# A change to a kernel

A Trainium2 kernel in raw Bass. Each change is traced through the code before it is run; then its result is given, and at the end why.

## The inputs

From the reference program:

~~~python
D_MODEL = 1024
BATCH = 1
SEQ = 128
DEPTH = 1
DEC_BATCH = 1
DEC_SEQ = 512
PAST_LEN = 128
GRID_W = 64
HEAD_DIM = 64
N_Q_HEADS = 8
N_KV_HEADS = 2
GQA_GROUP = N_Q_HEADS // N_KV_HEADS
D_ATTN = N_Q_HEADS * HEAD_DIM
D_KV = N_KV_HEADS * HEAD_DIM
RWKV_HEAD = 64
N_RWKV_HEADS = 8
D_RWKV = N_RWKV_HEADS * RWKV_HEAD
DECAY_LORA = 32
AAA_LORA = 32
GATE_LORA = 96
D_RWKV_IN = 3 * D_RWKV + 2 * DECAY_LORA + 2 * AAA_LORA + GATE_LORA
D_IN = D_ATTN + 2 * D_KV + D_RWKV_IN
D_MIX = D_ATTN + D_RWKV
RWKV_SPLITS = [D_RWKV, 2 * D_RWKV, 3 * D_RWKV, 3 * D_RWKV + 2 * DECAY_LORA, 3 * D_RWKV + 2 * DECAY_LORA + 2 * AAA_LORA]
N_GROUPS = 4
EXPERTS_PER_GROUP = 4
N_EXPERTS = N_GROUPS * EXPERTS_PER_GROUP
TOP_K_FINE = 2
D_EXPERT = 512
Q_BLOCK = 128
ROPE_THETA = 10000.0
NORM_EPS = 1e-6
GN_EPS = 64e-5
DECAY_SCALE = 0.6065306597
kernel_name = 'hymba_gqa_rwkv7_hmoe_diffusion_step'
~~~

The reference program's inputs, by name, type and shape:

~~~text
x_prompt: float32 [1, 128, 1024]
x_sample: float32 [1, 512, 1024]
cache_k: float32 [1, 1, 128, 2, 64]
cache_v: float32 [1, 1, 128, 2, 64]
state_rwkv: float32 [1, 1, 2, 8, 64, 64]
c: float32 [1, 1024]
c_ctx: float32 [1024]
w_mod: float32 [1, 1024, 6144]
b_mod: float32 [1, 6144]
norm1_g: float32 [1, 1024]
norm2_g: float32 [1, 1024]
w_in: float32 [1, 1024, 2528]
mu_shift: float32 [1, 2, 1760]
q_norm_g: float32 [1, 64]
k_norm_g: float32 [1, 64]
w0: float32 [1, 2, 512]
w_lora_up: float32 [1, 2, 32, 512]
a0: float32 [1, 2, 512]
a_lora_up: float32 [1, 2, 32, 512]
g_lora_up: float32 [1, 96, 512]
k_k: float32 [1, 512]
k_a: float32 [1, 512]
r_k: float32 [1, 8, 64]
ln_x_g: float32 [1, 512]
ln_x_b: float32 [1, 512]
w_out: float32 [1, 1024, 1024]
router_c: float32 [1, 1024, 4]
router_c_b: float32 [1, 4]
router_f: float32 [1, 1024, 16]
router_f_b: float32 [1, 16]
exp_gate: float32 [1, 16, 1024, 512]
exp_up: float32 [1, 16, 1024, 512]
exp_down: float32 [1, 16, 512, 1024]
~~~

## The kernel

This version passes the check below. Parts that the changes do not touch are left out, as marked.

~~~python
from contextlib import ExitStack
import numpy as np
import concourse.bass as bass
from concourse import mybir
F32 = mybir.dt.float32
I32 = mybir.dt.int32
ACT = mybir.ActivationFunctionType
ALU = mybir.AluOpType
AX = mybir.AxisListType
P = 128
D = 1024
KT = D // P
T_CTX, T_LAT = 128, 512
T = T_CTX + T_LAT
NTT = T // P
# ... lines 16 to 21 left out
D_RWKV = 512
NC4 = D_RWKV // P
LORA_IN = 128
GATE_LORA = 96
NET = 14
C = 64
NCH = T // C
DS = 0.6065306597
NG, EPG, NE = 4, 4, 16
FE = 512
QROWS = 32
CAPQ = (4, 3, 5, 2, 2, 4, 2, 2, 4, 3, 3, 3, 3, 4, 2, 2)
FIXED = (1, 0)
RANK_OF = (14, 15, 0, 8, 9, 1, 10, 11, 2, 4, 5, 6, 7, 3, 12, 13)
NR = sum(CAPQ) // 4
NOV = 12
SPARE_ROW = NE * T
# ... lines 39 to 44 left out
    at = 0
# ... lines 46 to 108 left out
class Chain:
    def __init__(self, eng, sem):
        self.eng, self.sem, self.n = eng, sem, 0
    def __call__(self, ins):
        self.n += 1
        ins.then_inc(self.sem, 1)
        self.eng.wait_ge(self.sem, self.n)
def build(nc, x_prompt, x_sample, cache_k, cache_v, state_rwkv, c, c_ctx, w_mod, b_mod, norm1_g, norm2_g, w_in,
# ... lines 117 to 120 left out
    with ctx:
        phase_sems = []
        def sem(name):
            one = nc.alloc_semaphore(name)
            phase_sems.append(one)
            return one
        top = [0]
        arena = ctx.enter_context(nc.sbuf_tensor("arena", [P, 53000], F32))
        ps = ctx.enter_context(nc.psum_tensor("ps", [P, 8, 512], F32))
        def view(at, *shape):
            n = int(np.prod(shape))
            assert at + n <= 53000, (at, n)
            v = arena[:, at:at + n]
            if len(shape) == 1:
                return v
            names = "abcdef"[:len(shape)]
            return v.rearrange("p (%s) -> p %s" % (" ".join(names), " ".join(names)), **dict(zip(names, shape)))
# ... lines 138 to 142 left out
        def cst(name, *shape):
            a, n = _CONST[name]
            v = const[:, a:a + n]
            if len(shape) < 2:
                return v
            names = "abcdef"[:len(shape)]
            return v.rearrange("p (%s) -> p %s" % (" ".join(names), " ".join(names)), **dict(zip(names, shape)))
# ... lines 150 to 161 left out
        LORA_AT = top[0]
        lora_w = take(D_RWKV)
        take(D_RWKV)
        lora_a = take(D_RWKV)
# ... lines 166 to 180 left out
        CB = top[0]
# ... lines 182 to 187 left out
        xg_d = nc.dram_tensor("gathered_tokens", (SPARE_ROW + P, D), F32, kind="Internal").ap()
        yg_d = nc.dram_tensor("expert_outputs", ((NR + NOV) * P, D), F32, kind="Internal").ap()
        mod_d = nc.dram_tensor("mod_scratch", (2, 4 * D), F32, kind="Internal").ap()
        MIX_SUMS_END = R + 4 * T + T + PAST + 8 * NC4 * T + 2 * NTT * D_RWKV + 24 * P + T + 120
        at = R
        xs = view(at, NTT, D); at += NTT * D
        shift1 = view(at, 2, D); gain1 = view(at + 2 * D, 2, D); at += 4 * D
        ring = view(at, 3, KT, 512); at += 3 * KT * 512
        hT = view(at, KT, T); at += KT * T
        htmp = view(at, 2, D); at += 2 * D
        raw = view(at, 2, T + 4); at += 2 * (T + 4)
        cond = view(at, 2, 2, KT); at += 4 * KT
        modrow = view(at, 2, 512); at += 1024
# ... lines 201 to 206 stand in the diff
        order1 = [(("mod", 0), 0), (("mod", 1), 1), (("mod", 2), 2), (("mod", 3), 0), (("qkv", 0), 1), (("qkv", 1), 2),
                  (("rw", 3), 0), (("rw", 0), 1), (("mod2", 0), 2), (("mod2", 1), 0), (("rw", 1), 2), (("mod2", 2), 0),
# ... lines 209 to 225 left out
        ld_const, ld_const2, ld_small, ld_ring0, ld_ring1, ld_ring2 = (
            sem(n) for n in ("ld_const", "ld_const2", "ld_small", "ld_ring0", "ld_ring1", "ld_ring2"))
# ... lines 228 to 243 left out
        at = max(at, MIX_SUMS_END)
# ... lines 245 to 247 left out
        lora_in, gate_in = rws[:, 12, :], rws[:, 13, :]
        lw_in = view(CB + NET * T + NCH * NC4 * C, T)
        ksq = view(R + NTT * D + 640, NC4, T)
        rk40 = view(LORA_AT + 3 * D_RWKV, P)
        ksq_ok, n_mm, n_ok, nstd_ok, rec_ok, tanh_ok, ones_row = (sem(n) for n in (
# ... lines 253 to 265 left out
        small = [
# ... lines 267 to 283 left out
        with nc.Block() as block:
            @block.sync
            def _(sp):
                for n, (what, slot) in enumerate(order1):
                    src, w = chunk_of(what)
                    if held_by[what]:
# ... lines 290 to 292 left out
                        elif kind == "qkv":
                            sp.wait_ge(qkv_mm, 2 * NTT)
                        elif kind == "rw":
                            sp.wait_ge(rw_mm, 2 + 4 * ((j + 1) % 4))
                        else:
                            sp.wait_ge(mod2_mm, j + 1)
                    sp.dma_start(ring[:, slot, :, 0:w], src).then_inc(ld_ring[slot], 16)
# ... lines 300 to 305 stand in the diff
                sp.wait_ge(qn_ok, 1)
# ... lines 307 to 315 left out
            @block.gpsimd
# ... lines 317 to 329 stand in the diff
                            "(j n) -> j n", n=512)).then_inc(ld_brow[g], 16)
# ... lines 331 to 336 left out
            def _(act):
# ... lines 338 to 345 left out
                def mod_copy(j):
# ... lines 347 to 349 left out
                    act.activation(modrow[:, j % 2, :], ps[:, j, :], ACT.Copy).then_inc(mod_cp, 1)
# ... lines 351 to 358 left out
                for j in range(2):
                    mod_copy(2 + j)
                    for cc in range(2):
                        act.wait_ge(bc_mm, 4 + 2 * j + cc + 1)
                        act.activation(shift1[:, cc, 512 * j:512 * (j + 1)], ps[:, 4 + 2 * j + cc, :], ACT.Copy).then_inc(bc_ok, 1)
                def h_turned(tt):
                    act.wait_ge(hT_mm, tt + 1)
                    b = 2 * (tt % 2)
                    act.activation(hT[:, :, tt * P:(tt + 1) * P],
                                   ps[:, b:b + 2, :].rearrange("p b (k t) -> p (b k) t", t=P), ACT.Copy).then_inc(hT_ok, 1)
                def q_out(tt):
                    act.wait_ge(qkv_mm, 2 * tt + 1)
                    act.activation(qk[:, tt, 0:512], ps[:, 4 + 2 * (tt % 2), :], ACT.Copy).then_inc(q_ok, 1)
# ... lines 372 to 384 left out
                def qk_turned(tt):
                    act.wait_ge(tq_mm, tt + 1)
                    if tt == 0:
                        act.activation(kT[:, T:T + PAST], ps[:, 6, P:2 * P], ACT.Copy)
# ... lines 389 to 395 stand in the diff
                    u = n % 2
# ... lines 397 to 401 left out
                    act.activation(raw[0:m, u, 1:129], ps[0:m, 2 + u, 0:T_CTX], ACT.Copy)
                    act.activation(raw[0:m, u, 130:642], ps[0:m, u, :], ACT.Copy)
                    act.activation(rws[0:m, e, 0:T_CTX], ps[0:m, 2 + u, 0:T_CTX], ACT.Copy, scale=mu_c0[0:m, e:e + 1])
                    act.activation(rws[0:m, e, T_CTX:], ps[0:m, u, :], ACT.Copy, scale=mu_c0[0:m, e:e + 1]).then_inc(raw_ok, 1)
                    if 1 <= n <= NTT:
                        qk_turned(n - 1)
                    if n in COPY_AT:
                        g = COPY_AT[n]
                        act.wait_ge(mod2_mm, 4 * g + 4)
                        act.activation(modrow[:, g, :], ps[:, 4 + g, :], ACT.Copy).then_inc(mod2_cp, 1)
                    if n == 7:
                        act.wait_ge(qn_ok, NTT)
# ... lines 414 to 421 stand in the diff
                        for c4 in range(NC4):
# ... lines 423 to 427 left out
            def _(dve):
# ... lines 429 to 446 left out
                def scaled(tt):
# ... lines 448 to 450 left out
                    dve.tensor_scalar(ssq[:, one], ssq[:, one], 1.0 / D, EPS, ALU.mult, ALU.add).then_inc(var_ok, 1)
# ... lines 452 to 473 left out
                        kv_out(tt - 2)
# ... lines 475 to 481 stand in the diff
                        ins = dve.tensor_tensor(mu_c0[0:m, lo:hi], mu_c0[0:m, lo:hi], mu[0:m, z, lo:hi], ALU.subtract)
                        ch(ins) if z == 0 or lo == 0 else ins.then_inc(mu_ready, 1)
# ... lines 484 to 486 left out
                ch(dve.tensor_reduce(hss.rearrange("p a b -> p (a b)"), sq.rearrange("p a (h d) -> p (a h) d", d=HD), AX.X, ALU.add))
# ... lines 488 to 490 left out
                def turned_heads(tt):
# ... lines 492 to 495 left out
                    ch(dve.tensor_tensor(r1, qk[:, tt, :].rearrange("p (h d) -> p h d", d=HD),
                                         hrs[:, tt, :].unsqueeze(2).to_broadcast([P, 10, HD]), ALU.mult))
                    if tt == 0:
                        for g in range(2):
                            dve.tensor_tensor(q_out[:, g], r1[:, 4 * g:4 * g + 4], gq.unsqueeze(1).to_broadcast([P, 4, HD]), ALU.mult)
                        dve.tensor_tensor(xh[:, 8:10], r1[:, 8:10], gk.unsqueeze(1).to_broadcast([P, 2, HD]), ALU.mult).then_inc(qn_ok, 1)
# ... lines 502 to 510 left out
                    for k in range(4):
                        ins = dve.tensor_tensor(o4[:, :, k, :], x4[:, :, k ^ 1, :],
# ... lines 513 to 519 left out
                for n, e in enumerate(E_ORDER):
                    m = P if e < NET - 1 else GATE_LORA
                    dve.wait_ge(raw_ok, n + 1)
                    r_, o = raw[0:m, n % 2, :], rws[0:m, e, :]
                    for k, off in ((0, 0), (1, 2)):
                        for (a, b), base in (((0, T_CTX), 0), ((T_CTX, T), T_CTX + 1)):
                            ins = dve.scalar_tensor_tensor(o[:, a:b], r_[:, base + off:base + off + b - a],
                                                           mu[0:m, k, e:e + 1], o[:, a:b], ALU.mult, ALU.add)
                            if k == 1 and a:
                                ins.then_inc(shift_ok, 1)
# ... lines 530 to 533 left out
                    if n == NTT:
                        for z in range(2):
                            dve.memset(lw_in[64 * z + 32:64 * z + 33, :], 1.0).then_inc(ones_row, 1)
# ... lines 537 to 555 left out
            def _(pe):
# ... lines 557 to 622 left out
                    mm.then_inc(n_mm, 1)
                def turn_heads(tt):
# ... lines 625 to 631 stand in the diff
                    pe.wait_ge(qn_ok, tt + 1)
                    pe.transpose(ps[:, 6, 0:P], qn[:, tt, 512:640], ident)
# ... lines 634 to 636 left out
                for n, e in enumerate(E_ORDER):
# ... lines 638 to 655 left out
                    for J in MOD2_AT.get(n, ()):
                        mod2(J)
        CHM = R + 4 * T + T + PAST
        chm = view(CHM, 2, NCH, NC4, 4, C)
        at = CHM + 8 * NC4 * T
        sigT = view(at, 2, NTT, D_RWKV)
        prob_c, probT_c = view(at, 2, 4, P), view(at + 8 * P, 2, 4, P); at += 2 * NTT * D_RWKV
        probT = view(at, 2, 2, 6, P); at += 2 * 2 * 6 * P
# ... lines 664 to 671 stand in the diff
        A_, R_, B_, K_ = range(4)
        def side_of(z, j):
# ... lines 674 to 680 stand in the diff
             "wl_mm", "sigw_ok", "al_mm", "siga_ok", "kf_ok", "cs_mm", "exps_ok", "bk_ok", "a_ok", "ops_done", "st_bo"))
        (xs_mm, cmax_ok, cexp_ok, cnorm_ok, ct_mm, ct_ok, cpv_mm, s_mm, max_ok, exp_ok, inv_ok, pt_mm, pt_ok, pv_mm, ev_ok, at_ok,
# ... lines 683 to 688 left out
        NP2 = len(PAIRS2)
# ... lines 690 to 693 left out
        def score_banks(g):
            return ps[:, 2 * g:2 * g + 2, :].rearrange("p b n -> p (b n)")[:, 0:640]
# ... lines 696 to 702 stand in the diff
            return NP2 - 1 if (i, g) == (NP2 - 1, 1) else i - 1 if g == 0 else -1
        def divisors(i):
            return probT[:, (i + 1) % 2, 0, 5] if i + 1 < NP2 else probT[:, i % 2, 1, 5]
# ... lines 706 to 712 left out
        STEPS = NCH
        NHEAD = 2 * NC4
        def chunk_at(z, s):
            f, n = (0, N_CTX) if s < N_CTX else (N_CTX, NCH - N_CTX)
# ... lines 717 to 722 left out
        def diagonal(v):
            return v.rearrange("p (b x) -> p b x", b=2)[:, :, 0:512].rearrange("p b (i j) -> p b i j", i=16)[:, :, :, 0:16]
# ... lines 725 to 736 left out
        def diag_out(act, to, banks, e0):
            return act.activation(to.rearrange("q c (p m) -> q p m c", p=2)[:, :, 4 * e0:4 * e0 + 8, :],
                                  ps[:, banks, 0:256].rearrange("q p (m c) -> q p m c", m=8), ACT.Copy, scale=-1.0)
        def solve(dve, ch, lo, hi):
            O = diagonal(Of)
            for i in range(lo, hi):
                pr = prod[:, :, 0:i, 0:i]
                column = Msf.rearrange("p (b x) -> p b x", b=2)[:, :, i:32 * i:32]
                ch(dve.tensor_tensor(pr, column.unsqueeze(2).to_broadcast([P, 2, i, i]),
                                     O[:, :, 0:i, 0:i].rearrange("p b j c -> p b c j"), ALU.mult))
                ch(dve.tensor_reduce(O[:, :, i, 0:i], pr, AX.X, ALU.add))
        MX0, MS0, OF0, PROD0 = (CB + n for n in (0, 1024, 2080, 3136))
        SOLVE_END = CB + 3648
        assert SOLVE_END <= CB + 8 * T
        Mx, Msf, Of, prod = view(MX0, 32, 32), view(MS0, 2 * 528), view(OF0, 2 * 528), view(PROD0, 2, 16, 16)
        EARLY = 11
        first_mm, first_out, ld_mask = sem("first_diag_mm"), sem("first_diag_ok"), sem("ld_mask")
        ROUND = ((0, 1, 2), (3, 4))
        PV = 6
# ... lines 756 to 773 stand in the diff
            @block.tensor
# ... lines 775 to 781 stand in the diff
                    for z in range(2):
                        r_ = slice(64 * z, 64 * z + 33)
                        pe.matmul(ps[:, 4 + 2 * (tt % 2) + z, :], lw_in[r_, tt * P:(tt + 1) * P], lora_w[r_, :], start=True, stop=True).then_inc(wl_mm, 1)
# ... lines 785 to 790 left out
                def bonus_sums(c4):
                    pe.wait_ge(rk_ok, c4 + 1)
                    if c4:
                        pe.wait_ge(bo_ok, c4)
                    for hf in range(2):
                        mm = pe.matmul(ps[:, 2 + hf, 0:T // 2], blockones, t_rk[c4 % 2][:, hf * T // 2:(hf + 1) * T // 2], start=True, stop=True)
                    mm.then_inc(bo_mm, 1)
                def spread_norm(c4):
# ... lines 799 to 801 left out
                    else:
                        pe.wait_ge(kk_ok, c4)
                    for tt in range(NTT):
                        mm = pe.matmul(ps[:, tt // 4, (tt % 4) * P:(tt % 4 + 1) * P], bsel[32 * c4:32 * c4 + 32, tt],
                                       rk40[32 * c4:32 * c4 + 32, :], start=True, stop=True)
# ... lines 807 to 821 stand in the diff
                                mm.then_inc(al_mm, 1)
                def running_sums(n, p):
                    c4, z = n // 2, 1 - n % 2
                    if n + p == 0:
                        pe.wait_ge(siga_ok, 2 * NC4)
                    else:
                        pe.wait_ge(exps_ok, 2 * n + p)
                    for i, tt in enumerate(ROUND[p]):
                        mm = pe.matmul(ps[:, 7, i * P:(i + 1) * P], sigT[:, z, tt, c4 * P:(c4 + 1) * P], upto[:, z], start=True, stop=True)
                    mm.then_inc(cs_mm, 1)
                def scores(i):
                    L, j = PAIRS2[i]
# ... lines 834 to 841 stand in the diff
                    for g in range(2):
                        pe.matmul(ps[:, 2 * g + 1, 0:PAST], group(qT, g)[:, j, tok], group(kT, g)[:, T:T + PAST],
                                  start=True, stop=True).then_inc(s_mm, 1)
                def ctx_scores(g):
                    if g == 0:
                        pe.wait_ge(exps_ok, 4 * NC4)
                    else:
                        pe.wait_ge(cexp_ok, 4)
                    for j in range(4):
                        mm = pe.matmul(ps[:, 7, j * P:(j + 1) * P], group(qT, g)[:, j, 0:P], group(kT, g)[:, 0:P], start=True, stop=True)
                    mm.then_inc(xs_mm, 1)
                def turn(i, g):
# ... lines 854 to 857 left out
                    else:
                        pe.wait_ge(siga_ok, 2 * NC4)
# ... lines 860 to 886 left out
                    spread_norm(c4)
# ... lines 888 to 910 stand in the diff
                pe.wait_ge(pt_ok, 2 * NP2)
# ... lines 912 to 915 left out
                values(NP2 - 1)
# ... lines 917 to 922 left out
            def _(act):
                def decays(k):
                    act.wait_ge(wl_mm, k + 1)
                    act.activation(sigT[:, k % 2, k // 2, :], ps[:, 4 + k % 4, :], ACT.Sigmoid).then_inc(sigw_ok, 1)
                def values_turned(tt):
                    act.wait_ge(vt_mm, tt + 1)
                    act.activation(vt[:, tt].rearrange("q p j n -> q j p n"), ps[:, tt % 2, :].rearrange("q (j p n) -> q j p n", j=NC4, p=2),
                                   ACT.Copy).then_inc(vt_ok, 1)
                def rates(c4):
                    for z in range(2):
                        act.wait_ge(al_mm, 2 * c4 + z + 1)
                        act.activation(part(z, B_, c4).rearrange("p (b c) t -> p b c t", b=2),
                                       two_banks(rate_bank(c4, z)).rearrange("p b (c t) -> p b c t", t=C), ACT.Sigmoid, bias=a0v[:, z, c4:c4 + 1]).then_inc(siga_ok, 1)
                def key_factors(c4):
                    act.wait_ge(siga_ok, 2 * c4 + 2)
# ... lines 938 to 940 left out
                def exps(n, p):
                    c4, z = n // 2, 1 - n % 2
                    act.wait_ge(cs_mm, 2 * n + p + 1)
                    if n >= 2 and p == 0:
                        act.wait_ge(ops_done, n - 1)
# ... lines 946 to 951 left out
                def ctx_exps(g):
                    act.wait_ge(cmax_ok, g + 1)
                    for j in range(4):
                        m = 32 + 4 * g + j
                        act.activation(prob_c[:, g, j], ps[:, 7, j * P:(j + 1) * P], ACT.Exp, bias=negmax[:, m:m + 1],
                                       accum_out=rsum[:, m:m + 1]).then_inc(cexp_ok, 1)
                def exponent(i, g):
# ... lines 959 to 962 left out
                    act.activation(prob[:, g], score_banks(g), ACT.Exp, bias=negmax[:, n:n + 1],
                                   accum_out=rsum[:, n:n + 1]).then_inc(exp_ok, 1)
                def turned(i, g):
# ... lines 966 to 970 left out
                    act.activation(probT[:, i % 2, g, 0:tiles].rearrange("p y t -> p (y t)"), whole(4, tiles * P), ACT.Copy).then_inc(pt_ok, 1)
# ... lines 972 to 977 left out
                for c4 in range(NC4):
# ... lines 979 to 984 stand in the diff
                act.wait_ge(bo_ok, NC4)
                act.dma_start(bonus_d, rws[:, 8:12, :].rearrange("p a t -> p (a t)")).then_inc(st_bo, 16)
                for i in range(NP2):
                    turned(i, 0)
                    if 1 <= i < NP2 - 1:
                        exps((i + 1) // 2, (i + 1) % 2)
                    if i + 1 < NP2:
                        exponent(i + 1, 0)
                    turned(i, 1)
                    if i + 1 < NP2:
                        exponent(i + 1, 1)
                    if i in (0, 2, 4):
                        key_factors(1 + i // 2)
# ... lines 998 to 1008 stand in the diff
                attn_store(NLAT, NLAT - 1)
                act.wait_ge(cpv_mm, 1)
                act.wait_ge(st_aT[0], 32)
                act.activation(attnT[0], ps[:, 7, :].rearrange("p (j t) -> p j t", t=P), ACT.Copy).then_inc(at_ok, 1)
# ... lines 1013 to 1018 left out
            def _(dve):
# ... lines 1020 to 1024 left out
                def bonus(c4):
# ... lines 1026 to 1029 left out
                    dve.tensor_tensor(v_, two_banks(2), v_, ALU.mult).then_inc(bo_ok, 1)
                def unit_keys(c4):
                    dve.wait_ge(kkb_mm, c4 + 1)
                    dve.scalar_tensor_tensor(part(0, A_, c4), by_chunk(rws[:, 4 + c4, :]), kkv[:, c4:c4 + 1], by_chunk(whole(0)), ALU.mult, ALU.mult).then_inc(kk_ok, 1)
                def product(n, k):
# ... lines 1035 to 1037 left out
                    if k == 0:
                        dve.wait_ge(siga_ok, 2 * c4 + 2)
# ... lines 1040 to 1043 left out
                    elif k == 2:
                        dve.wait_ge(exps_ok, 2 * n + 2)
                        dve.wait_ge(bk_ok, 2 * n + 1)
                        if n:
                            dve.wait_ge(ops_done, n)
# ... lines 1049 to 1054 left out
                    elif k == 3:
                        dve.tensor_tensor(B__, B__, ei, ALU.mult)
                    elif k == 4:
                        dve.wait_ge(bk_ok, 2 * n + 2)
                        dve.tensor_tensor(K__, K__, ei, ALU.mult)
                    else:
                        dve.wait_ge(a_ok, n + 1)
                        dve.tensor_tensor(R__, R__, by_chunk(rws[:, c4, :]), ALU.mult).then_inc(ops_done, 1)
                def maximum(i, g):
# ... lines 1064 to 1069 stand in the diff
                def divided(i):
                    L, j = PAIRS2[i]
                    if j == 0 and L >= 2:
                        dve.wait_ge(st_aT[L % 2], 16 * (L // 2))
                    dve.wait_ge(pv_mm, i + 1)
                    dve.wait_ge(pt_ok, min(2 * i + 3, 2 * NP2))
                    dve.tensor_tensor(attnT[L % 2][:, j], ps[:, PV, j * P:(j + 1) * P], divisors(i), ALU.mult).then_inc(ev_ok, 1)
# ... lines 1077 to 1083 left out
                dve.wait_ge(kk_ok, NC4)
                maximum(0, 0)
                maximum(0, 1)
                for i in range(NP2):
                    product(i // 2, 3 * (i % 2))
                    inverted(i)
                    if i >= 2:
                        divided(i - 2)
                    if i + 1 < NP2:
                        maximum(i + 1, 0)
# ... lines 1094 to 1115 stand in the diff
                nc.clear_and_free_semaphores(phase_sems)
        YACC = CHM + 8 * NC4 * T
# ... lines 1118 to 1124 stand in the diff
                if zone[0] + n <= zone[1]:
                    zone[0] += n
# ... lines 1127 to 1131 left out
        Mxs = [Mx, view(YACC + 3 * NHEAD * C, 32, 32), Mx]
# ... lines 1133 to 1201 left out
        with nc.Block() as block:
            @block.sync
            def _(sp):
                assert steps_until(1, 0, 2) <= 2 and steps_until(0, 0, 4) <= 4
                assert steps_until(1, 7, NCH) <= 6 and steps_until(1, 4, 7) <= 8
                for s in range(2, STEPS):
# ... lines 1208 to 1211 left out
                    for k, done in enumerate((d1_mm, l5_mm, d2_mm)):
# ... lines 1213 to 1215 left out
                        if s in (2, 3):
                            n = k if s == 2 else 3
                            half = slice(512 * (n % 2), 512 * (n % 2) + 512)
                            sp.dma_start(gate1[:, n // 2, half], mod_d[n // 2, half].partition_broadcast(P)).then_inc(ld_g1, 16)
                        elif s in (4, 5):
# ... lines 1221 to 1225 left out
                    if s == 3:
                        sp.wait_ge(so_ok, 1)
                        for z in range(2):
# ... lines 1229 to 1235 stand in the diff
                    if s >= 2:
                        pool.wait_ge(y_mm, s - 1)
# ... lines 1238 to 1251 left out
            def _(pe):
# ... lines 1253 to 1263 left out
                def inner(s):
# ... lines 1265 to 1268 left out
                    for p in range(2):
                        for j in range(NC4):
                            h = p * NC4 + j
                            for z in range(2):
                                X = (T1 if z == 0 else T2)[g % 2]
# ... lines 1274 to 1432 left out
            def _(act):
# ... lines 1434 to 1436 left out
                def kb_out(s):
                    for z in range(2):
                        act.wait_ge(t_mm[z], s + 1)
                        act.activation(KB[s % 2][:, z].rearrange("q j n -> q (j n)"), ps[:, BSN + z, :], ACT.Copy).then_inc(kb_ok[z], 1)
                def inverse_out(s):
                    act.wait_ge(xt_mm, s + 1)
                    act.activation(XTf[s % 2].rearrange("q h n -> q (h n)"), ps[:, BINV, 0:256], ACT.Copy, scale=-1.0).then_inc(xt_ok, 1)
# ... lines 1444 to 1456 left out
                for s in range(STEPS):
                    more = s + 1 < STEPS
                    act.wait_ge(rhs_mm, s + 1)
                    act.activation(RHc.rearrange("q (p j) n -> q p (j n)", p=2), ps[:, right_banks, 0:256], ACT.Copy).then_inc(rh_ok, 1)
                    act.wait_ge(d1_mm, s + 1)
                    act.activation(all_heads(U1), ps[:, BRHS, :], ACT.Copy).then_inc(u1_ok, 1)
# ... lines 1463 to 1466 left out
                    if s == 2:
                        act.wait_ge(so_mm, 1)
                        act.activation(stage_out.rearrange("p z j n -> p (z j n)"), ps[:, BDIAG, :], ACT.Copy).then_inc(so_ok, 1)
                    act.wait_ge(d2_mm, s + 1)
                    act.activation(all_heads(rows(UV[s % 2], 0)[:, 0]), rows(ps, 0)[:, BRHS, :], ACT.Copy).then_inc(u_ok[0], 1)
                    if s == 2:
                        act.wait_ge(ms_ok, 1)
                    for z in range(2):
                        if not visited(z, s):
                            q = token_half(z, s)
                            act.wait_ge(y_mm, s + 1)
                            act.activation(out_place(rows(ytok, q)[:, chunk_at(z, s) // 2]), outs(q), ACT.Copy).then_inc(y_ok[z], 1)
# ... lines 1479 to 1481 left out
            def _(dve):
# ... lines 1483 to 1495 left out
                def masked(s, z):
                    dve.wait_ge(g_mm[z], s + 1)
                    dve.tensor_tensor(G[s % 2][:, z].rearrange("q (i y) n -> q i (y n)", y=2),
                                      ps[:, 2 * z:2 * z + 2, :].rearrange("q b (x n) -> q (b x) n", x=2),
                                      mask_s[:, z].rearrange("q y n -> q (y n)").unsqueeze(1).to_broadcast([P, NC4, 4 * C]), ALU.mult).then_inc(g_ok[z], 1)
                def z_out(s):
                    dve.wait_ge(w4_mm, s + 1)
                    dve.tensor_tensor(Zc, ps[:, BINNER, 0:256].rearrange("q (h n) -> q h n", n=32),
                                      eye32.unsqueeze(1).to_broadcast([P, NHEAD, 32]), ALU.add).then_inc(z4_ok, 1)
# ... lines 1505 to 1516 left out
                for s in range(STEPS):
# ... lines 1518 to 1534 left out
                    if more:
# ... lines 1536 to 1541 left out
                        for z in range(2):
                            by_pair = ps[:, BSN, :].rearrange("q (y j n) -> q y j n", y=2, j=NC4)[:, z]
                            dve.tensor_tensor(S1[:, z], S1[:, z] if s else by_pair,
                                              pc_all[:, z, :, chunk_at(z, s)].unsqueeze(2).to_broadcast([P, NC4, C]), ALU.mult).then_inc(s_ok[z], 1)
# ... lines 1546 to 1635 left out
        with nc.Block() as block:
            @block.sync
            def _(sp):
# ... lines 1639 to 1646 left out
                for i, dst, done in ((2, gain2, ld_m2), (1, shift2, ld_m2), (3, gate2, ld_g2b)):
                    for cc in range(2):
                        sp.dma_start(dst[:, cc, :], mod_d[cc, D * i:D * (i + 1)].partition_broadcast(P)).then_inc(done, 16)
# ... lines 1650 to 1668 left out
            def _(act):
# ... lines 1670 to 1680 left out
                for c4 in range(NC4):
                    ins = act.activation(bonus2[:, c4, :], bonus2[:, c4, :], ACT.Identity, bias=lnbv[:, c4:c4 + 1])
                ins.then_inc(bl_ok, 1)
# ... lines 1684 to 1687 left out
                def x2_turned(tt):
                    act.wait_ge(h2T_mm, 2 * tt + 1)
                    act.activation(h2T_of(tt, 0), ps[:, 6, :].rearrange("p (k t) -> p k t", t=P), ACT.Copy).then_inc(h2T_ok, 1)
                    if tt < NTT - 1:
                        act.wait_ge(h2T_mm, 2 * tt + 2)
                        act.activation(h2T_of(tt, 1), ps[:, 7, :].rearrange("p (k t) -> p k t", t=P), ACT.Copy).then_inc(h2T_ok, 1)
# ... lines 1694 to 1834 left out
            def _(dve):
# ... lines 1836 to 1867 left out
                def routing_weights():
                    dve.wait_ge(ld_cols, 64)
                    for cc in range(2):
                        ins = dve.tensor_tensor(shift_w[:, cc], router, mod_cols[:, 1, cc].unsqueeze(2).to_broadcast([P, KT, NG + NE]), ALU.mult)
                    ins.then_inc(rw_ok, 1)
                    for cc in range(2):
                        ins = dve.tensor_tensor(route_w[:, cc], router, mod_cols[:, 0, cc].unsqueeze(2).to_broadcast([P, KT, NG + NE]), ALU.mult)
                    ins.then_inc(rw_ok, 1)
                def base_row():
                    dve.wait_ge(base_mm, 1)
                    both = ps[:, 1, 160:160 + 2 * KT * (NG + NE)].rearrange("p (c k n) -> p c n k", c=2, k=KT)
                    for cc in range(2):
                        ins = dve.tensor_reduce(base[:, cc], both[:, cc], AX.X, ALU.add)
                    ch(ins)
                    ch(dve.tensor_tensor(base, base, rbias.unsqueeze(1).to_broadcast([P, 2, NG + NE]), ALU.add))
                def residual(tt, halves=(0, 1)):
# ... lines 1884 to 1888 left out
                    for half in halves:
# ... lines 1890 to 1892 left out
                        ins = dve.tensor_tensor(xs2[:, tt, cols], xs2[:, tt, cols], h2[tt][:, cols], ALU.add)
                        if half or tt == NTT - 1:
                            ins.then_inc(x2_ok if half else x2a_ok, 1)
                def scale_of(tt):
# ... lines 1897 to 1901 left out
                    dve.tensor_scalar(ssq[:, tt:tt + 1], ssq[:, tt:tt + 1], 1.0 / D, EPS, ALU.mult, ALU.add).then_inc(v2_ok, 1)
# ... lines 1903 to 1918 left out
                def choose(b, t0, t1):
                    n, ts = t1 - t0, slice(t0, t1)
                    dve.wait_ge(lg_mm, t1)
                    for tt in range(t0, t1):
                        ins = dve.scalar_tensor_tensor(logits[:, tt], ps[:, (0, 0, 1, 1, 0)[tt], tt * 32:tt * 32 + NG + NE], rstd[:, tt:tt + 1],
# ... lines 1924 to 1936 left out
                    for r, hot in ((0, hot1), (1, hot2)):
                        ins = dve.tensor_tensor(E12[:, r, ts].rearrange("p t (g e) -> p t g e", g=NG),
# ... lines 1939 to 2027 left out
        with nc.Block() as block:
# ... lines 2029 to 2065 left out
            def _(pe):
# ... lines 2067 to 2113 left out
                with pe.If(more > 0):
                    for one in (o_gm, o_um, o_ym):
                        pe.nop().then_inc(one, 1)
                    pe.wait_ge(yo_a, NR)
                    pe.wait_ge(yo_v, NR)
# ... lines 2119 to 2145 left out
            def _(act):
# ... lines 2147 to 2149 left out
                def x_out(r):
                    act.wait_ge(xgT_mm, r + 1)
                    act.activation(xgT, ps[:, XT0:XT0 + 2, :].rearrange("p b (k t) -> p (b k) t", t=P), ACT.Copy).then_inc(xgT_ok, 1)
                def h_out(r):
                    act.wait_ge(hT6_mm, r + 1)
                    act.activation(hidT, ps[:, HT, :].rearrange("p (k t) -> p k t", t=P), ACT.Copy).then_inc(hT6_ok, 1)
                def y_out(r):
# ... lines 2157 to 2159 left out
                    act.activation(yo[:, 0:512], ps[:, Y0, :], ACT.Copy).then_inc(yo_a, 1)
                    act.wait_ge(yo_a, r + 1)
                    act.wait_ge(yo_v, r + 1)
                    act.dma_start(yg_d[r * P:(r + 1) * P, :], yo).then_inc(y_st, 16)
# ... lines 2164 to 2178 left out
                act.wait_ge(y_st, 16 * NR)
                act.wait_ge(over_ok, 1)
                more = n_over(act)
                with act.If(more > 0):
                    with act.Fori(0, NOV) as j:
                        with act.If(j < more):
                            row = act.value_load(over_i[0:1, bass.ds(j + 1 + NOV, 1)], min_val=0, max_val=SPARE_ROW)
                            act.dma_start(xg[0], xg_d[bass.ds(row, P), :]).then_inc(o_rows, 16)
# ... lines 2187 to 2353 left out
~~~

## The check

Each version is built for the chip and then run in the instruction-level simulator with its race detector on. The run must end, and the outputs must be finite and agree with the reference within bounds. A version can fail by a data race, a semaphore race, a deadlock, NaN or inf, wrong values, a read of memory that it has not written, or a refusal by the build. The simulator fills memory that was never written with NaN and refuses most reads of bytes that still belong to an earlier tile.

## Change 1, to the kernel above

~~~diff
--- before.py
+++ after.py
@@ -201,6 +201,13 @@
         brow2 = view(at, 2, 512); at += 1024
         junk = htmp
         kcache = view(at, P); at += P
+        ztile = view(LORA_AT + D_RWKV, 512)
+        z_set, z_done = sem("ztile_set"), nc.alloc_semaphore("zero_done")
+        ZERO_BEHIND = {6: range(0, 7), 7: (7,), 8: (8,), 9: (9,), 10: (10,)}
+        ZERO_LATE = range(11, NE)
+        def zero_region(sp, e, ztile):
+            sp.dma_start(xg_d[e * T:(e + 1) * T, :].rearrange("(p b) (h n) -> p (b h) n", p=P, n=512),
+                         ztile.unsqueeze(1).to_broadcast([P, 2 * NTT, 512])).then_inc(z_done, 16)
         MOD1, NMOD2, NRW = 4, 8, 4
         E_ORDER = [12, 13] + list(range(12))
         MOD2_AT = {3: (0,), 5: (1,), 7: (2,), 9: (3,), 10: (4,), 11: (5,), 12: (6, 7)}
@@ -300,6 +307,10 @@
                     for tt in TOKENS_AFTER.get(n, ()):
                         src_x = x_prompt[0] if tt == 0 else x_sample[0, (tt - 1) * P:tt * P, :]
                         sp.dma_start(xs[:, tt, :], src_x).then_inc(ld_x[tt], 16)
+                    if n == 6:
+                        sp.wait_ge(z_set, 1)
+                    for e in ZERO_BEHIND.get(n, ()):
+                        zero_region(sp, e, ztile)
                     if n == 5:
                         sp.dma_start(const[:, EARLY_CONST:], consts[:, EARLY_CONST:NCONST]).then_inc(ld_const2, 16)
                 sp.wait_ge(kv_ok, NTT)
@@ -317,13 +328,15 @@
             def _(pool):
                 pool.memset(cond32, 0.0).then_inc(cond_zero, 1)
                 pool.memset(raw, 0.0).then_inc(raw_zero, 1)
+                pool.memset(ztile, 0.0).then_inc(z_set, 1)
                 pool.wait_ge(h_ok, 1)
                 for dst, src in small:
                     pool.dma_start(dst, src, allow_slow_non_contiguous=True).then_inc(ld_small, 16)
                 for z in range(2):
                     pool.dma_start(lora_w[64 * z:64 * z + 32, :], w_lora_up[0, z]).then_inc(ld_small, 16)
                     pool.dma_start(lora_w[64 * z + 32:64 * z + 33, :], w0[0, z].unsqueeze(0)).then_inc(ld_small, 16)
-                    pool.dma_start(lora_a[64 + 32 * z:96 + 32 * z, :], a_lora_up[0, z]).then_inc(ld_small, 16)
+                    for g in range(2):
+                        pool.dma_start(lora_a[64 * g + 32 * z:64 * g + 32 * z + 32, :], a_lora_up[0, z]).then_inc(ld_small, 16)
                 for g in range(2):
                     for cc in range(2):
                         pool.dma_start(brow2[4 * cc:4 * cc + 4, g, :], b_mod[0, 2048 * (1 + g):2048 * (2 + g)].rearrange(
@@ -389,7 +402,7 @@
                     act.activation(kT[:, tt * P:(tt + 1) * P], ps[:, 6, 0:P], ACT.Copy)
                     act.activation(qT[:, :, tt * P:(tt + 1) * P], ps[:, 7, :].rearrange("p (j t) -> p j t", t=P),
                                    ACT.Copy).then_inc(tq_ok, 1)
-                act.wait_ge(ld_small, 16 * (len(small) + 6))
+                act.wait_ge(ld_small, 16 * (len(small) + 8))
                 act.wait_ge(raw_zero, 1)
                 for n, e in enumerate(E_ORDER):
                     m = P if e < NET - 1 else GATE_LORA
@@ -414,8 +427,9 @@
                         act.wait_ge(shift_ok, 2)
                         act.activation(gate_in[0:GATE_LORA, :], gate_in[0:GATE_LORA, :], ACT.Sigmoid)
                         for z in range(2):
-                            ins = act.activation(lw_in[64 * z:64 * z + 32, :], lora_in[32 * z:32 * z + 32, :], ACT.Tanh)
-                        ins.then_inc(tanh_ok, 1)
+                            act.activation(lw_in[64 * z:64 * z + 32, :], lora_in[32 * z:32 * z + 32, :], ACT.Tanh).then_inc(tanh_ok, 1)
+                        act.wait_ge(tanh_ok, 2)
+                        act.activation(lora_in[0:64, :], lora_in[64:128, :], ACT.Copy).then_inc(tanh_ok, 1)
                     if n == 10:
                         act.wait_ge(shift_ok, 10)
                         act.wait_ge(tq_mm, NTT)
@@ -475,7 +489,7 @@
                 kv_out(NTT - 2)
                 kv_out(NTT - 1)
                 dve.wait_ge(ld_const2, 16)
-                dve.wait_ge(ld_small, 16 * (len(small) + 6))
+                dve.wait_ge(ld_small, 16 * (len(small) + 8))
                 ch(dve.memset(mu_c0, 1.0))
                 for z in range(2):
                     for m, lo, hi in ((P, 0, NET - 1), (GATE_LORA, NET - 1, NET)):
@@ -625,7 +639,7 @@
                     if tt == 0:
                         pe.wait_ge(q_ok, NTT)
                         pe.wait_ge(kv_ok, NTT)
-                        pe.wait_ge(ld_small, 16 * (len(small) + 6))
+                        pe.wait_ge(ld_small, 16 * (len(small) + 8))
                         pe.transpose(ps[:, 6, P:2 * P], kcache, ident)
                     else:
                         pe.wait_ge(tq_ok, tt)
@@ -664,8 +678,8 @@
         t_ei = [view(at, T), lw_in]; at += T
         t_rk = [t_ei[0], probT.rearrange("p a g y t -> p (a g y t)")[:, 0:T]]
         negmax, rsum, rinv = view(at, 40), view(at + 40, 40), view(at + 80, 40); at += 120
-        zrow = view(53000 - D, D)
-        assert at <= 53000 - D, at
+        zrow = view(53000 - 512, 512)
+        assert at <= 53000 - 512, at
         vt = view(CB + NET * T, NTT, 2, NC4, C)
         attnT = [view(_CONST["rope_c"][0], 4, P), rws[:, 12, 0:4 * P].rearrange("p (j t) -> p j t", t=P)]
         prob = view(LORA_AT, 2, 640)
@@ -674,7 +688,7 @@
             return z ^ (j % 2)
         def place_of(z, k, j):
             return 5 - k if side_of(z, j) and k >= B_ else k
-        z_set, z_done = sem("zrow_set"), nc.alloc_semaphore("zero_done")
+        z_again = sem("zrow_set")
         (rk_ok, vt_mm, vt_ok, bo_mm, bo_ok, kkb_mm, kk_ok, wl_mm, sigw_ok,
          al_mm, siga_ok, kf_ok, cs_mm, exps_ok, bk_ok, a_ok, ops_done, st_bo) = (sem(n) for n in (
              "rk_ok", "vt_mm", "vt_ok", "bo_mm", "bo_ok", "kkb_mm", "kk_ok",
@@ -696,7 +710,7 @@
         def two_banks(b, m=P):
             return ps[0:m, b:b + 2, 0:T // 2]
         def rate_bank(c4, z):
-            return 4 - 4 * (c4 % 2) + 2 * z
+            return 4 * (c4 % 2) + 2 * z
         def whole(b, n=T):
             return ps[:, b:b + 2, :].rearrange("p b n -> p (b n)")[:, 0:n]
         def divisors_with(i, g):
@@ -756,18 +770,18 @@
         with nc.Block() as block:
             @block.sync
             def _(sp):
-                sp.wait_ge(z_set, 1)
-                for e in range(NE):
-                    sp.dma_start(xg_d[e * T:(e + 1) * T, :].rearrange("(b p) n -> p b n", p=P),
-                                 zrow.unsqueeze(1).to_broadcast([P, NTT, D])).then_inc(z_done, 16)
-                sp.dma_start(xg_d[SPARE_ROW:, :], zrow).then_inc(z_done, 16)
-                sp.dma_start(yg_d[NR * P:, :].rearrange("(b p) n -> p b n", p=P),
-                             zrow.unsqueeze(1).to_broadcast([P, NOV, D])).then_inc(z_done, 16)
+                sp.wait_ge(z_again, 1)
+                for e in ZERO_LATE:
+                    zero_region(sp, e, zrow)
+                sp.dma_start(xg_d[SPARE_ROW:, :].rearrange("p (h n) -> p h n", n=512), zrow.unsqueeze(1).to_broadcast([P, 2, 512])).then_inc(z_done, 16)
+                sp.dma_start(yg_d[NR * P:, :].rearrange("(p b) (h n) -> p (b h) n", p=P, n=512),
+                             zrow.unsqueeze(1).to_broadcast([P, 2 * NOV, 512])).then_inc(z_done, 16)
+                sp.wait_ge(z_done, 16 * (NE + 2))
             @block.gpsimd
             def _(pool):
                 for u in range(2):
                     pool.wait_ge(st_row[u], 32)
-                pool.memset(zrow, 0.0).then_inc(z_set, 1)
+                pool.memset(zrow, 0.0).then_inc(z_again, 1)
                 pool.wait_ge(kkb_mm, NC4)
                 pool.dma_start(mask_s.rearrange("p z a n -> p (z a n)"), consts[:, NCONST:]).then_inc(ld_mask, 16)
                 pool.wait_ge(ld_mask, 16)
@@ -775,7 +789,7 @@
             def _(pe):
                 def decay_logits(tt):
                     if tt == 0:
-                        pe.wait_ge(tanh_ok, 1)
+                        pe.wait_ge(tanh_ok, 3)
                         pe.wait_ge(ones_row, 2)
                     if tt >= 2:
                         pe.wait_ge(sigw_ok, 2 * tt - 2)
@@ -807,15 +821,15 @@
                     mm.then_inc(kkb_mm, 1)
                 def rate_logits(c4):
                     if c4 == 0:
-                        pe.wait_ge(sigw_ok, 2 * NTT)
-                    elif c4 == 1:
                         pe.wait_ge(kk_ok, NC4)
                         pe.wait_ge(bo_ok, NC4)
+                    elif c4 == 1:
+                        pe.wait_ge(sigw_ok, 2 * NTT)
                     else:
                         pe.wait_ge(siga_ok, 2 * c4 - 2)
                     for hf in range(2):
                         for z in range(2):
-                            r_ = slice(64 + 32 * z, 96 + 32 * z)
+                            r_ = slice(64 * hf + 32 * z, 64 * hf + 32 * z + 32)
                             mm = pe.matmul(ps[:, rate_bank(c4, z) + hf, 0:T // 2], lora_a[r_, c4 * P:(c4 + 1) * P],
                                            lora_in[r_, hf * T // 2:(hf + 1) * T // 2], start=True, stop=True)
                             if hf == 1:
@@ -834,8 +848,7 @@
                     if i:
                         pe.wait_ge(exp_ok, 2 * i)
                     else:
-                        pe.wait_ge(kk_ok, NC4)
-                        pe.wait_ge(bo_ok, NC4)
+                        pe.wait_ge(siga_ok, 2 * NC4 - 2)
                     tok = slice((L + 1) * P, (L + 2) * P)
                     for g in range(2):
                         pe.matmul(ps[:, 2 * g, :], group(qT, g)[:, j, tok], group(kT, g)[:, P:T], start=True, stop=True)
@@ -888,23 +901,23 @@
                 decay_logits(4)
                 for c4 in range(NC4):
                     rate_logits(c4)
+                scores(0)
                 running_sums(0, 0)
-                scores(0)
                 running_sums(0, 1)
                 for i in range(NP2):
                     turn(i, 0)
                     if i + 1 < NP2:
                         scores(i + 1)
                     turn(i, 1)
-                    if i < NP2 - 2:
-                        running_sums(1 + i // 2, i % 2)
-                    else:
-                        ctx_scores(i - (NP2 - 2))
                     if i == NP2 - 1:
                         pe.wait_ge(ops_done, 2 * NC4)
                         pe.wait_ge(exp_ok, 2 * NP2)
                         for n in range(4):
                             diag_blocks(pe, n, (n - n % 2, n - n % 2 + 1), n % 2).then_inc(first_mm, 1)
+                    if i < NP2 - 2:
+                        running_sums(1 + i // 2, i % 2)
+                    else:
+                        ctx_scores(i - (NP2 - 2))
                     if i:
                         values(i - 1)
                 pe.wait_ge(cnorm_ok, 1)
@@ -979,6 +992,7 @@
                     rates(c4)
                 exps(0, 0)
                 exps(0, 1)
+                act.wait_ge(z_done, 16 * ZERO_LATE[0])
                 exponent(0, 0)
                 exponent(0, 1)
                 key_factors(0)
@@ -998,11 +1012,12 @@
                     if i in (5, 9, 13):
                         act.wait_ge(ev_ok, i - 1)
                         attn_store(i // 4, i // 4 - 1)
-                    if i >= NP2 - 2:
-                        ctx_exps(i - (NP2 - 2))
+                    if i == NP2 - 2:
+                        ctx_exps(0)
                 for n in range(0, 4, 2):
                     act.wait_ge(first_mm, n + 2)
                     diag_out(act, Mx, slice(n, n + 2), n).then_inc(first_out, 1)
+                ctx_exps(1)
                 act.wait_ge(ct_mm, 1)
                 act.activation(probT_c.rearrange("p g j t -> p g (j t)"), ps[:, 4:6, :], ACT.Copy).then_inc(ct_ok, 1)
                 act.wait_ge(ev_ok, NP2)
@@ -1064,6 +1079,10 @@
                     n = 2 * i + g
                     dve.wait_ge(s_mm, n + 1)
                     dve.tensor_reduce(negmax[:, n:n + 1], score_banks(g), AX.X, ALU.max, negate=True).then_inc(max_ok, 1)
+                def ctx_maximum(g):
+                    dve.wait_ge(xs_mm, g + 1)
+                    dve.tensor_reduce(negmax[:, 32 + 4 * g:36 + 4 * g], ps[:, 7, :].rearrange("p (j t) -> p j t", t=P), AX.X, ALU.max,
+                                      negate=True).then_inc(cmax_ok, 1)
                 def inverted(i):
                     dve.wait_ge(exp_ok, 2 * i + 2)
                     dve.reciprocal(rinv[:, 2 * i:2 * i + 2], rsum[:, 2 * i:2 * i + 2]).then_inc(inv_ok, 1)
@@ -1094,22 +1113,23 @@
                         maximum(i + 1, 1)
                     product(i // 2, 3 * (i % 2) + 1)
                     product(i // 2, 3 * (i % 2) + 2)
-                    if i >= NP2 - 2:
-                        g = i - (NP2 - 2)
-                        m4 = negmax[:, 32 + 4 * g:36 + 4 * g]
-                        dve.wait_ge(xs_mm, g + 1)
-                        dve.tensor_reduce(m4, ps[:, 7, :].rearrange("p (j t) -> p j t", t=P), AX.X, ALU.max, negate=True).then_inc(cmax_ok, 1)
-                divided(NP2 - 2)
+                    if i == NP2 - 2:
+                        ctx_maximum(0)
+                dve.wait_ge(ops_done, 2 * NC4)
+                ch(dve.memset(Of, 0.0))
+                ch(dve.tensor_copy(diagonal(Of), cst("eye16", 16, 16).unsqueeze(1).to_broadcast([P, 2, 16, 16])))
+                ctx_maximum(1)
+                dve.wait_ge(first_out, 2)
+                ch(dve.transpose(Msf[:, 0:1024], Mx.rearrange("p c m -> p (c m)")))
+                solve(dve, ch, 1, 5)
                 dve.wait_ge(cexp_ok, 8)
                 ch(dve.reciprocal(rinv[:, 32:40], rsum[:, 32:40]))
                 dve.tensor_tensor(prob_c.rearrange("p g j t -> p (g j) t"), prob_c.rearrange("p g j t -> p (g j) t"),
                                   rinv[:, 32:40].unsqueeze(2).to_broadcast([P, 8, P]), ALU.mult).then_inc(cnorm_ok, 1)
-                ch(dve.memset(Of, 0.0))
-                ch(dve.tensor_copy(diagonal(Of), cst("eye16", 16, 16).unsqueeze(1).to_broadcast([P, 2, 16, 16])))
+                divided(NP2 - 2)
+                solve(dve, ch, 5, 8)
                 divided(NP2 - 1)
-                dve.wait_ge(first_out, 2)
-                ch(dve.transpose(Msf[:, 0:1024], Mx.rearrange("p c m -> p (c m)")))
-                solve(dve, ch, 1, EARLY)
+                solve(dve, ch, 8, EARLY)
         with nc.Block() as block:
             @block.gpsimd
             def _(pool):
@@ -1118,7 +1138,7 @@
         yacc = view(YACC, NCH, NC4, C)
         ytok = view(YACC, NTT, NHEAD, C)
         zones = [[SOLVE_END, CB + 13 * T], [CB + NET * T + NCH * NC4 * C, R], [R, CHM],
-                 [YACC + NCH * NC4 * C, 53000 - D], [LORA_AT, LORA_AT + 4 * D_RWKV]]
+                 [YACC + NCH * NC4 * C, 53000], [LORA_AT, LORA_AT + 4 * D_RWKV]]
         def place_tile(*shape):
             n = int(np.prod(shape))
             for zone in zones:
@@ -1229,7 +1249,6 @@
                             for p in range(2):
                                 sp.dma_start(new_state[0, 0, z].rearrange("(j p) v k -> p v j k", p=2)[p], rows(stage_out[:, z], p)).then_inc(st_state, 16)
                 sp.wait_ge(st_state, 64)
-                sp.wait_ge(z_done, 16 * (NE + 2))
             @block.gpsimd
             def _(pool):
                 for s in range(STEPS):
~~~

### Trace

1. Hunks in order.
   - Block 1 names: `ztile` (arena `LORA_AT+512`, 512 words), `z_set`, `z_done`, `ZERO_BEHIND`, `ZERO_LATE`, `zero_region`.
   - SP: eleven zero DMAs among the ring loads.
   - Pool: memset of `ztile`; `lora_a` loaded twice; `ld_small` +8 at three waits.
   - ACT: `tanh_ok` 1 becomes 3, plus a copy into `lora_in[0:64]`.
   - `zrow` shrinks to 512 words; `z_again` is new.
   - `rate_bank` is swapped.
   - Block 2 SP: the late zero DMAs and a final `z_done` wait.
   - PE: waits of rates and scores; `diag_blocks` ahead of the second `ctx_scores`.
   - ACT: a `z_done` wait; `ctx_exps(1)` after `diag_out`.
   - DVE: tail reordered.
   - The fourth zone reaches 53000; the block 3 `z_done` wait is removed.

2. Shapes of the zero DMAs. A region is 640 x 1024. `(p b) (h n) -> p (b h) n` gives p=128, b=5, h=2. The b stride is 1024 and the h stride 512, so they merge to 10 runs of 512, matching `[P, 2 * NTT, 512]`. The `yg_d` tail is 1536 rows, b=12, giving 24 = `2 * NOV`. The spare region is 2 runs. The source only repeats, and each destination element is named once. Coverage is 0..6, 7, 8, 9, 10, then 11..15, so 16 regions plus 2, total 18*16 = 288 = `16 * (NE + 2)`. This agrees.

3. First use of `ztile`. The Pool memset increments `z_set`, and SP waits for it at n=6 before the first region. Pool reaches the memset without any wait, so the SP wait cannot block. The words are the discarded `take(D_RWKV)` between `lora_w` and `lora_a`. Lines 166 to 180 are left out, but no printed line names those words in block 1.

4. `lora_a`: g=0 fills partitions 0..63 and g=1 fills 64..127. Each z now gives 1+1+2 DMAs, 8 in all, and all three waits ask for `len(small) + 8`. This is the full total, so no partial count is used.

5. `lora_in` copy. Both Tanh instructions read `lora_in[0:64]` and increment `tanh_ok` to 2. ACT waits for 2, then copies 64..127 to 0..63 and makes it 3. The source was finished by `shift_ok` 2 (entries 12 and 13). PE waits for `tanh_ok` 3 before decay and rate matmuls. The write-after-read and the later read are both held.

6. Rate matmuls. Row tile `64*hf + 32*z` goes to bank `4*(c4%2) + 2z + hf`: tile 0 to banks 0/4, 32 to 2/6, 64 to 1/5, 96 to 3/7. Could two row tiles collide in one bank? Each bank keeps one row tile throughout the rates. The Trainium skill's PSUM page requires software to separate different row tiles in one bank; here they are in different banks. c4=0 takes banks 0..3 after `kk_ok` 4 and `bo_ok` 4. c4=1 takes 4..7 after `sigw_ok` 10. c4=2 waits `siga_ok` 2 and c4=3 waits 4, the previous users of their banks.

7. `scores(0)` now waits `siga_ok` 6, which is c4=2 read out of banks 0..3. `running_sums(0,0)` uses bank 7 after `siga_ok` 8. Both are sound, and ACT reaches `siga_ok` 8 without needing scores.

8. Tail deadlock test. At i=14 PE runs `ctx_scores(0)` after `exps_ok` 16, DVE gives `cmax_ok` 1, and ACT gives `cexp_ok` 4. At i=15 PE waits `ops_done` 8 and `exp_ok` 32. DVE's `divided(13)` needs `pv_mm` 14, from `values(13)` issued at i=14. PE then issues the four diagonals and `ctx_scores(1)`. ACT does both `diag_out`s and waits `cmax_ok` 2. DVE waits `ops_done`, sets `Of`, and runs `ctx_maximum(1)` on `xs_mm` 2. Then `first_out` 2, `cexp_ok` 8, `cnorm_ok`, and `divided(14)` on `pv_mm` 15 from `values(14)`. No cycle shows in the printed lines.

9. Tail memory. `Of` lies at CB+2080..3136, over `rws` 3 and 4. The last products read there; DVE waits `ops_done` 8 before the memset. `Mx` at CB..1024 is written after `first_mm`, itself behind `ops_done`. Diagonals enter banks 0..3 after `exp_ok` 32. The chunks 1..5, 5..8, 8..11 of `solve` are contiguous. Closed.

10. `zrow` and the fourth zone. Block 3 may place tiles in the last 512 words. SP now waits `z_done` 288 at the end of its block 2 stream. 288 is the sum of every increment, so all zero DMAs have landed. Closed.

11. Reuse of `ztile`. `prob = view(LORA_AT, 2, 640)` covers words 0..1279 and so all of `ztile` (512..1023). The first writer is `exponent(0, 0)`: `prob[:, 0]` writes 0..639. The guard is `act.wait_ge(z_done, 16 * ZERO_LATE[0])`, i.e. 176 = 11*16. Does 176 mean the eleven `ztile` DMAs are finished? SP in block 2 waits only on `z_again`, then issues region 11 and others, each adding 16 to the same `z_done`. The `z_again` memset waits for `st_row[0]` and `st_row[1]`, which are other stores. No printed line between the last `ztile` region and region 11 waits for `z_done` 176. SP's own first `z_done` wait is the 288 one, after all issues.

12. Can increments of regions 11.. stand in for those of 0..10? All go through SP's queue. The Trainium skill's DMA page says each of up to 16 engines posts its +1 separately, that completion is not FIFO per issuing engine, and that with two DMAs in flight on one semaphore a wait can pass on the later one's early completions. Region 10 at 15 of 16 and region 11 at 1 of 16, if both were in flight, would give 160+15+1 = 176. ACT would then write `prob[:, 0]` while one engine of region 10 still reads `ztile`. Nothing printed holds SP from issuing region 11 before the ACT wait: `z_again` does not depend on ACT's exponents as printed.

13. Does the end of block 1 settle it? The passing code let `z_done` DMAs run from block 2 past its end into block 3's wait, so the semaphore was meant to count across block ends; no printed line makes a block end wait for DMAs. Elsewhere in-flight DMAs have separate semaphores (`ld_x[tt]`, `ld_ring[slot]`, `st_aT[L % 2]`), and `ld_small` is awaited at its full total.

14. Weighing. Shapes, banks, diagonals and the DVE tail close. The open doubt is the partial wait at 176 on a semaphore that receives 288, with later increments not shown to be ordered against it. As a wait that different increments can meet, it should be reported as a semaphore race; the possible overwrite of `ztile` under a reading DMA is its consequence and ranks second. Values would usually still be right, and a detector that takes one queue as ordered would let it pass, so some doubt remains.

Verdict before the run: it fails with a semaphore race (chance of passing: 30 in 100).

### Result

The version passed the check. It also gave the right result on a Trainium2 chip.

## Why change 1 passed

A near version failed with a data race:

~~~text
RaceCondition: Single-core race (core 0)
WRITE(arena) without proper synchronization with prior op READ(arena) that updates zero_done to 256, but this WRITE only waited on zero_done >= 176. The prior op is SDMA packets on HWDGE queue of SP (qSPDynamicHW) engines 0,1,2,3,4,5,6,7,8,9,10,11,12,13,14,15 (#45 on engine 0).
Prior Instruction I-1262 :  SP DMACopy out=[dt.float32@gathered_tokens_set+9830400:[[512, 1280], [1, 1], [1, 512]]] in=[dt.float32@arena_set+3511:[[53000, 128], [0, 10], [1, 512]]] queue=qSPDynamicHW mode=Copy oob_is_err=True cce_op=AluOpType.bypass single_packet=False ant_dge_precooked=False  update:S[zero_done]+=16
[cut]
~~~

From that version to this one (the hunks that bear on the fault; one other is left out):

~~~diff
--- before.py
+++ after.py
@@ -206,5 +206,5 @@
         ZERO_BEHIND = {6: range(0, 7), 7: (7,), 8: (8,), 9: (9,), 10: (10,)}
         ZERO_LATE = range(11, NE)
-        def zero_region(sp, e):
+        def zero_region(sp, e, ztile):
             sp.dma_start(xg_d[e * T:(e + 1) * T, :].rearrange("(p b) (h n) -> p (b h) n", p=P, n=512),
                          ztile.unsqueeze(1).to_broadcast([P, 2 * NTT, 512])).then_inc(z_done, 16)
@@ -311,5 +311,5 @@
                         sp.wait_ge(z_set, 1)
                     for e in ZERO_BEHIND.get(n, ()):
-                        zero_region(sp, e)
+                        zero_region(sp, e, ztile)
                     if n == 5:
                         sp.dma_start(const[:, EARLY_CONST:], consts[:, EARLY_CONST:NCONST]).then_inc(ld_const2, 16)
@@ -679,5 +679,6 @@
         t_rk = [t_ei[0], probT.rearrange("p a g y t -> p (a g y t)")[:, 0:T]]
         negmax, rsum, rinv = view(at, 40), view(at + 40, 40), view(at + 80, 40); at += 120
-        assert at <= 53000, at
+        zrow = view(53000 - 512, 512)
+        assert at <= 53000 - 512, at
         vt = view(CB + NET * T, NTT, 2, NC4, C)
         attnT = [view(_CONST["rope_c"][0], 4, P), rws[:, 12, 0:4 * P].rearrange("p (j t) -> p j t", t=P)]
@@ -688,4 +689,5 @@
         def place_of(z, k, j):
             return 5 - k if side_of(z, j) and k >= B_ else k
+        z_again = sem("zrow_set")
         (rk_ok, vt_mm, vt_ok, bo_mm, bo_ok, kkb_mm, kk_ok, wl_mm, sigw_ok,
          al_mm, siga_ok, kf_ok, cs_mm, exps_ok, bk_ok, a_ok, ops_done, st_bo) = (sem(n) for n in (
@@ -769,9 +771,10 @@
             @block.sync
             def _(sp):
+                sp.wait_ge(z_again, 1)
                 for e in ZERO_LATE:
-                    zero_region(sp, e)
-                sp.dma_start(xg_d[SPARE_ROW:, :].rearrange("p (h n) -> p h n", n=512), ztile.unsqueeze(1).to_broadcast([P, 2, 512])).then_inc(z_done, 16)
+                    zero_region(sp, e, zrow)
+                sp.dma_start(xg_d[SPARE_ROW:, :].rearrange("p (h n) -> p h n", n=512), zrow.unsqueeze(1).to_broadcast([P, 2, 512])).then_inc(z_done, 16)
                 sp.dma_start(yg_d[NR * P:, :].rearrange("(p b) (h n) -> p (b h) n", p=P, n=512),
-                             ztile.unsqueeze(1).to_broadcast([P, 2 * NOV, 512])).then_inc(z_done, 16)
+                             zrow.unsqueeze(1).to_broadcast([P, 2 * NOV, 512])).then_inc(z_done, 16)
                 sp.wait_ge(z_done, 16 * (NE + 2))
             @block.gpsimd
@@ -779,4 +782,5 @@
                 for u in range(2):
                     pool.wait_ge(st_row[u], 32)
+                pool.memset(zrow, 0.0).then_inc(z_again, 1)
                 pool.wait_ge(kkb_mm, NC4)
                 pool.dma_start(mask_s.rearrange("p z a n -> p (z a n)"), consts[:, NCONST:]).then_inc(ld_mask, 16)
@@ -989,4 +993,5 @@
                 exps(0, 0)
                 exps(0, 1)
+                act.wait_ge(z_done, 16 * ZERO_LATE[0])
                 exponent(0, 0)
                 exponent(0, 1)
~~~

The weakest place is `prob`, `view(LORA_AT, 2, 640)`, which covers `ztile` at `LORA_AT + D_RWKV`. ACT overwrites it from `exponent(0, 0)` on, so no zero DMA may still read it then.

In the near version `zero_region(sp, e)` and both tail DMAs took `ztile` in the second block too. The message names a READ(arena) whose destination offset 9830400 is 15 * 640 * 1024, so region 15, bringing `zero_done` to 256. The WRITE had waited only for 176. It is likely the exponent's output, as the message does not name it.

Here `zero_region(sp, e, zrow)` and both tail DMAs read `view(53000 - 512, 512)`. Only regions 0 to 10 read `ztile`: eleven DMAs, 176, exactly what `act.wait_ge(z_done, 16 * ZERO_LATE[0])` asks. `zrow` is set before `z_again`, `assert at <= 53000 - 512` keeps the named tiles off it, and SP waits for 288 before the block ends, ahead of the wider fourth zone.

The near message reports 176, although the near version has no `z_done` wait in front of `exponent(0, 0)`; one hunk is left out, so what supplied the 176 is not pinned. That the checker accepts 176 for the first eleven is inferred from the pass. One correct chip run does not prove that order.

The trace in hindsight. Steps 11 to 14 turned the guard into the fault. Step 12 said "Nothing printed holds SP from issuing region 11 before the ACT wait". That is true of the ACT wait, but the needed question was whether region 11's increments are ordered after those that the wait counted. SP first passes `sp.wait_ge(z_again, 1)`, behind Pool's `pool.wait_ge(st_row[u], 32)` and the `zrow` memset. Step 11 dismissed these as "other stores"; but the near version has no `z_again`, yet its message already reports 176, so they are likely not what orders region 11 behind the first eleven. The partial-count concern rested on the DMA page, but possible overlap was ranked as a checker failure.

Step 13 is true as far as the print goes: the old wait stood in the third block, and no printed line makes a block end wait for DMAs. It adds only that no printed line shows what the block end proves about region 10. Step 14's forecast, that the wait "should be reported as a semaphore race", is false: the checker reported nothing here, and for the near version it reported a data race on a read beyond the 176. The printed partition itself showed the intent: exactly eleven `ztile` readers against `16 * ZERO_LATE[0]`, and every later reader on `zrow`. The trace counted this correctly, then gave passing only 30.

To carry over. When a zero source is reused while DMAs read it, list which DMAs read those exact words and compare their total with the overwriter's wait. For a partial count on a shared semaphore, ask whether each increment that it leaves out is ordered after the wait or after the increments that it counts.
